# A change to a kernel

A Trainium2 kernel in Tile. Each change is traced through the code before it is run; then its result is given, and at the end why.

## The inputs

From the reference program:

~~~python
D_MODEL = 2048
BATCH = 1
SEQ = 256
DEPTH = 1
MIX_WIDTH = D_MODEL
ATTN_WIDTH = MIX_WIDTH // 2
SSM_WIDTH = MIX_WIDTH - ATTN_WIDTH
HEAD_DIM = 64
N_Q_HEADS = ATTN_WIDTH // HEAD_DIM
KV_RATIO = 8
N_KV_HEADS = N_Q_HEADS // KV_RATIO
KV_DIM = N_KV_HEADS * HEAD_DIM
WINDOW = 128
SSM_GROUP = 16
N_SSM_GROUPS = SSM_WIDTH // SSM_GROUP
STATE = 64
IN_COLS = ATTN_WIDTH + 2 * KV_DIM + SSM_WIDTH
D_FF = ((8 * D_MODEL // 3 + 255) // 256) * 256
CONV_WIDTH = 3
EPS = 1e-6
NEG = -1e30
kernel_name = "hybrid_swa_s5_convffn_sandwich_adaln"
_drawn_inputs = setup_inputs
def setup_inputs(seed: int = 0) -> dict:
    key = jax.random.key(seed)
    ks = jax.random.split(key, 32)
    nrm = jax.random.normal
    G, P, H = N_SSM_GROUPS, STATE, SSM_GROUP
    return {
        "x": nrm(ks[0], (BATCH, SEQ, D_MODEL), jnp.float32),
        "c": nrm(ks[1], (BATCH, D_MODEL), jnp.float32),
        "w_ada": nrm(ks[2], (DEPTH, D_MODEL, 6 * D_MODEL), jnp.float32) * (0.5 * D_MODEL ** -0.5),
        "b_ada": nrm(ks[3], (DEPTH, 6 * D_MODEL), jnp.float32) * 0.02,
        "g_pre_mix": 1.0 + 0.1 * nrm(ks[4], (DEPTH, D_MODEL), jnp.float32),
        "g_post_mix": 1.0 + 0.1 * nrm(ks[5], (DEPTH, D_MODEL), jnp.float32),
        "w_in": nrm(ks[6], (DEPTH, D_MODEL, IN_COLS), jnp.float32) * D_MODEL ** -0.5,
        "attn_sinks": nrm(ks[7], (DEPTH, N_Q_HEADS), jnp.float32),
        "lam_re": -0.5 + 0.01 * nrm(ks[8], (DEPTH, G, P), jnp.float32),
        "lam_im": jnp.pi * jnp.arange(P, dtype=jnp.float32)[None, None, :]
                  + 0.01 * nrm(ks[9], (DEPTH, G, P), jnp.float32),
        "log_step": jax.random.uniform(ks[10], (DEPTH, G), jnp.float32,
                                       minval=math.log(1e-3), maxval=math.log(1e-1)),
        "ssm_b_re": nrm(ks[11], (DEPTH, G, P, H), jnp.float32) * (2 * H) ** -0.5,
        "ssm_b_im": nrm(ks[12], (DEPTH, G, P, H), jnp.float32) * (2 * H) ** -0.5,
        "ssm_c_re": nrm(ks[13], (DEPTH, G, H, P), jnp.float32) * 0.5,
        "ssm_c_im": nrm(ks[14], (DEPTH, G, H, P), jnp.float32) * 0.5,
        "ssm_d": nrm(ks[15], (DEPTH, G, H), jnp.float32),
        "w_glu": nrm(ks[16], (DEPTH, SSM_WIDTH, SSM_WIDTH), jnp.float32) * SSM_WIDTH ** -0.5,
        "g_attn_out": 1.0 + 0.1 * nrm(ks[17], (DEPTH, ATTN_WIDTH), jnp.float32),
        "g_ssm_out": 1.0 + 0.1 * nrm(ks[18], (DEPTH, SSM_WIDTH), jnp.float32),
        "w_out": nrm(ks[19], (DEPTH, MIX_WIDTH, D_MODEL), jnp.float32) * MIX_WIDTH ** -0.5,
        "g_pre_ffn": 1.0 + 0.1 * nrm(ks[20], (DEPTH, D_MODEL), jnp.float32),
        "g_post_ffn": 1.0 + 0.1 * nrm(ks[21], (DEPTH, D_MODEL), jnp.float32),
        "w_up": nrm(ks[22], (DEPTH, D_MODEL, 2 * D_FF), jnp.float32) * D_MODEL ** -0.5,
        "conv_w": nrm(ks[23], (DEPTH, CONV_WIDTH, 2 * D_FF), jnp.float32) * CONV_WIDTH ** -0.5,
        "conv_b": nrm(ks[24], (DEPTH, 2 * D_FF), jnp.float32) * 0.01,
        "w_down": nrm(ks[25], (DEPTH, D_FF, D_MODEL), jnp.float32) * D_FF ** -0.5,
    }
def setup_inputs(seed=0):
    import zlib
    import numpy as np
    out = dict(_drawn_inputs(seed))
    spreads = {}
    factors = {'attn_sinks': 3.227, 'lam_re': 8.0, 'conv_b': 7.389}
    for name, (base, spread) in spreads.items():
        noise = np.random.default_rng([zlib.crc32(name.encode()), seed]).standard_normal(out[name].shape)
        drawn = base * np.exp(spread * noise) if base else spread * noise
        out[name] = __import__('jax').numpy.asarray(drawn.astype(out[name].dtype))
    for name, factor in factors.items():
        out[name] = (out[name] * factor).astype(out[name].dtype)
    return out
~~~

## The kernel

This version passes the check below. Parts that the changes do not touch are left out, as marked.

~~~python
import math
from contextlib import ExitStack
import concourse.bass as bass
import concourse.tile as tile
from concourse import mybir
from concourse._compat import with_exitstack
F32 = mybir.dt.float32
F32R = mybir.dt.float32r
AF = mybir.ActivationFunctionType
ALU = mybir.AluOpType
AX = mybir.AxisListType
PSUM = bass.MemoryType.PSUM
DRAM = bass.MemoryType.DRAM
P = 128
D = 2048
KD = D // P
S = 256
FF = 5632
KF = FF // P
HD = 64
T = 8
NC = S // T
NQ = 32
SH = 16
EPS = 1e-6
NEG = -1e30
LATE = 11
DV = (2, 3)
MAGIC = 12582912.0
TWO_PI = 2.0 * math.pi
TP1 = 6.28125
# ... lines 32 to 42 stand in the diff
               ("g_attn", 8), ("g_ssm", 8), ("sinks", 16), ("lam_re", 32), ("lam_im", 32), ("log_step", 32)):
    C1[_n] = (_off, _w)
    _off += _w
C1W = _off
C1A = C1["lam_re"][0]
def dap(ap, offset, dims):
    return bass.AP(tensor=ap.tensor, offset=ap.offset + offset, ap=[list(d) for d in dims])
@with_exitstack
def decoder_layer(ctx: ExitStack, tc: tile.TileContext, i, out):
    nc = tc.nc
    ctx.enter_context(tc.manual_schedule(engines={mybir.EngineType.SP}))
    V, A, G, PE = nc.vector, nc.scalar, nc.gpsimd, nc.tensor
# ... lines 55 to 67 left out
    const = ctx.enter_context(tc.tile_pool(name="const", bufs=1, reuse_waits="tile"))
    rawp = ctx.enter_context(tc.tile_pool(name="rawp", bufs=6, reuse_waits="tile"))
    keep = ctx.enter_context(tc.tile_pool(name="keep", bufs=1, reuse_waits="tile"))
    dram = ctx.enter_context(tc.tile_pool(name="dram", bufs=1, space=DRAM))
    psum = ctx.enter_context(tc.tile_pool(name="psum", bufs=1, space=PSUM))
    def bank(b, name):
        return psum.tile([P, 512], F32, tag=f"b{b}", name=name)
    cnt = [0]
    def raw(src, cols, name, q=None):
        cnt[0] += 1
        t = rawp.tile([P, 2048], F32, tag="raw", name=f"{name}_{cnt[0]}")
        (q or nc.sync).dma_start(t[:, :cols], src)
        return t
    c1 = const.tile([P, C1A], F32, name="c1")
    nc.sync.dma_start(c1, i["consts"][:, :C1A])
    def col(name):
        o_, w_ = C1[name]
        return c1[:, o_:o_ + w_]
    ident = col("ident")
# ... lines 87 to 92 left out
    stat = const.tile([P, 64], F32, name="stat")
    neg_half = const.tile([P, 2], F32, name="neg_half")
    V.memset(neg_half, -0.5)
    ones = const.tile([P, 32], F32, name="ones")
    V.memset(ones, 1.0)
    sel = const.tile([P, 1], F32, name="sel")
    V.reduce_sum(sel, ident[:, ::32], axis=AX.X)
    csil = const.tile([P, KD], F32, name="csil")
    A.activation(csil, col("cT"), AF.Exp, scale=-1.0)
    V.tensor_scalar_add(csil, csil, 1.0)
    V.reciprocal(csil, csil)
    V.tensor_mul(csil, csil, col("cT"))
    s0 = ExitStack()
    s0.enter_context(tc.manual_schedule(engines={mybir.EngineType.Pool}))
# ... lines 107 to 113 stand in the diff
    bp1 = const.tile([P, 6 * KD], F32, name="bp1")
# ... lines 115 to 128 stand in the diff
    def rstd_of(dst, sums, width, n):
        V.tensor_scalar(dst, sums, 1.0 / n, EPS, ALU.mult, ALU.add)
        G.tensor_tensor(dst, dst, neg_half[:, :width], ALU.pow)
    def act_scale(dst, src, s_):
        A.activation(dst, src, AF.Copy, scale=s_)
    act = ctx.enter_context(tc.tile_pool(name="act", bufs=1, reuse_waits="tile"))
    s1 = ExitStack()
    s1p = ExitStack()
    p1 = s1.enter_context(tc.tile_pool(name="p1", bufs=1, reuse_waits="tile"))
    p2b = s1.enter_context(tc.tile_pool(name="p2b", bufs=1, reuse_waits="tile"))
    p2 = s1p.enter_context(tc.tile_pool(name="p2", bufs=1, reuse_waits="tile", side="right"))
    hT = [act.tile([P, 8, S], F32, tag=f"A{j}", name=f"hT{j}") for j in range(2)]
    xsq = p1.tile([P, 2, D], F32, tag="Z0", name="xsq")
    czd = p2.tile([P, 2048], F32, tag="X", name="czd")
    rbc = czd[:, 1664:1664 + S]
    for tt in range(2):
        V.tensor_tensor_reduce(xsq[:, tt], x0[:, tt], x0[:, tt], 1.0, 0.0, ALU.mult, ALU.add, accum_out=stat[:, tt:tt + 1])
    t1 = p1.tile([P, 4096], F32, tag="Z1", name="t1")
# ... lines 147 to 160 left out
    G.tensor_tensor(edt, e_col, log_dt, ALU.pow)
    rstd_of(stat[:, 2:4], stat[:, 0:2], 2, D)
    for tt in range(2):
        for k in range(0, KD, 4):
            ps = bank(4 + (k // 4) % 2, "ps_xt")
            for kk in range(4):
                PE.transpose(ps[:, kk * P:(kk + 1) * P], x0[:, tt, (k + kk) * P:(k + kk + 1) * P], ident)
            A.copy(hT[k // 8][:, k % 8:k % 8 + 4, tt * P:(tt + 1) * P], ps.rearrange("p (a b) -> p a b", a=4))
    def norm_rows(dst, r, ps):
        for tt in range(2):
            diag = xsq[:, 0, tt * P:(tt + 1) * P]
# ... lines 172 to 183 stand in the diff
    ld_win(0)
    ld_ada(1)
    b_in = tmp1(2, NQ, SH)
    nc.sync.dma_start(b_in, i["ssm_b"])
    b_re, b_im = b_in[:, 0], b_in[:, 1]
    mag, ang, nn, rr, ab, sn, cs = (tmp1(NQ) for _ in range(7))
    dt = edt
    V.tensor_mul(mag, lr, dt)
    G.tensor_tensor(mag, e_col, mag, ALU.pow)
# ... lines 193 to 204 left out
    A.activation(cs, ab, AF.Sin, scale=-1.0, bias=half_pi)
# ... lines 206 to 225 left out
    den, t0, am1, fr, fi = (tmp1(NQ) for _ in range(5))
# ... lines 227 to 271 left out
        ps = bank(7, "ps_wt")
# ... lines 273 to 278 left out
    bd = p2b.tile([P, 2, NQ, 2 * SH], F32, tag="V", name="bd")
    G.memset(bd, 0.0)
    dd = p2.tile([P, 2, 3 * P], F32, tag="s", name="dd", bufs=2)[:, 0, :P].rearrange("p (a b) -> p a b", a=T)
    G.dma_start(dd, i["d_diag"])
    mask = p2.tile([P, 2 * P], F32, name="mask")
    G.dma_start(mask, i["mask"])
    c_in = czd[:, 0:1024].rearrange("p (a b c) -> p a b c", a=2, b=NQ)
    ztmp = czd[:, 1152:1664].rearrange("p (a b c) -> p a b c", a=QN, b=T)
    ld_win(1)
    nc.sync.dma_start(c_in, i["ssm_c"])
    Z = []
    def z_chunk(qc, e=G, ztmp=ztmp):
        if qc == 0:
            Z.extend(p1.tile([P, NQ, T, SH], F32, tag=f"Z{r}", name=f"Z{r}") for r in range(2))
        qs = slice(qc * QN, (qc + 1) * QN)
        pr, pi, pn = (pw[r][:, qs, :T] for r in range(3))
# ... lines 295 to 302 stand in the diff
    def ld_winb(k4):
        wb[k4] = raw(i["w_in_b"][k4], 2048, "winb")
    def proj_a(k, cts):
        hk = hT[k // 8][:, k % 8]
# ... lines 307 to 341 stand in the diff
        for k in range(-1, KD):
            n = k + 1
            if n == 2:
                sv = ExitStack()
                sv.enter_context(tc.manual_schedule(engines={mybir.EngineType.DVE}))
            turn = W_AT.index(k) if k in W_AT else None
            if 1 < n < KD:
# ... lines 349 to 363 stand in the diff
                    w_turn(turn, 0)
                proj_a(k, range(8, 11))
                if turn is not None:
                    w_turn(turn, 1)
                proj_a(k, range(11, 14))
            if n == 2:
                sc_re, sc_im, sc_t = a8[0][:, :, 0], a8[1][:, :, 1], a8[1][:, :, 0]
                G.tensor_copy(sc_re[:, :, 0], pw[0][:, :, T])
                G.tensor_copy(sc_im[:, :, 0], pw[1][:, :, T])
                for m in (1, 2, 4):
                    t = sc_t[:, :, :m]
                    sr = sc_re[:, :, m - 1:m].to_broadcast([P, NQ, m])
                    si = sc_im[:, :, m - 1:m].to_broadcast([P, NQ, m])
                    zr, zi = sc_re[:, :, :m], sc_im[:, :, :m]
                    orr, oi = sc_re[:, :, m:2 * m], sc_im[:, :, m:2 * m]
                    G.tensor_mul(orr, zr, sr)
                    G.tensor_mul(t, zi, si)
                    G.tensor_sub(orr, orr, t)
                    G.tensor_mul(oi, zr, si)
                    G.tensor_mul(t, zi, sr)
                    G.tensor_add(oi, oi, t)
                G.tensor_copy(a8[0][:, :, 1], sc_re)
                G.tensor_scalar_mul(a8[1][:, :, 0], sc_im, -1.0)
            if n in W_AT:
                w_chunk(W_AT.index(n), V)
            if n == W_AT[-1] + 1:
                for g2 in range(2):
                    A.copy(bd[g2 * HD:(g2 + 1) * HD, :, :, g2 * SH:(g2 + 1) * SH], bb[g2 * HD:(g2 + 1) * HD])
                kd = p1.tile([P, P, T], F32, tag="bb", name="kd")
                ztmp2 = kd[:, :P // 2].rearrange("p (a b c) d -> p a b (c d)", a=QN, b=T)
            if n in Z_AT:
                z_chunk(Z_AT.index(n), V, ztmp2)
# ... lines 396 to 404 stand in the diff
        row = dram.tile(list(src.shape), F32, name=f"row_{cnt[0]}")
        nc.gpsimd.dma_start(row, src)
        return row
# ... lines 408 to 414 stand in the diff
    def proj_held(acc, held, tt, n):
        tk = slice(tt * P, (tt + 1) * P)
        half, n2 = n // 2, n % 2
        for _, kk, nk, hi, lo, wh, wl, of in held:
            if of == half:
                for a_, b_, last in ((hi, wh, False), (hi, wl, False), (lo, wh, True)):
                    PE.matmul(acc[tt * 4 + n], lhsT=a_[:, tk], rhs=b_[:, n2 * 512:(n2 + 1) * 512],
                              start=False, stop=(kk == nk - 1 and last))
    def proj_tokens(acc, kk, nk, hi, lo, wh, wl, half, tts=(0, 1)):
        for tt in tts:
            tk = slice(tt * P, (tt + 1) * P)
            for a_, b_, first, last in ((hi, wh, True, False), (hi, wl, False, False), (lo, wh, False, True)):
                for n2 in range(2):
                    PE.matmul(acc[tt * 4 + half * 2 + n2], lhsT=a_[:, tk], rhs=b_[:, n2 * 512:(n2 + 1) * 512],
                              start=(kk == 0 and first), stop=(kk == nk - 1 and last))
    s1m = ExitStack()
    s1m.enter_context(tc.manual_schedule(engines={mybir.EngineType.PE}))
# ... lines 432 to 446 stand in the diff
        pairs.append((ps[:, 2 * P:2 * P + 2], part, vec * KD + m))
    def cols():
        res, part, o = pairs.pop(0)
        ada_cols(part, 2, res)
        A.copy(ada[:, o:o + 2], res)
    accB = []
    def mm_winb(k4, kk):
        if k4 + kk == 0:
            accB.extend(bank(b, f"accB{b}") for b in (5, 6))
        wt = wb[k4]
        k = 4 * k4 + kk
        for ct in range(4):
            PE.matmul(accB[ct // 2][:, (ct % 2) * S:(ct % 2 + 1) * S], lhsT=wt[:, kk * 512 + ct * P:kk * 512 + (ct + 1) * P],
                      rhs=hT[k // 8][:, k % 8], start=(k == 0 and ct % 2 == 0), stop=(k == KD - 1), skip_group_check=True)
    uT = act.tile([P, 2, T, 4, NC], F32, tag="B0", name="uT")
    ud = dram.tile([2, T, SH, 8, 4 * NC], F32, name="ud")
    U = act.tile([P, 2, 8, 4, NC], F32, tag="B1", name="U")
    for b in range(4):
        m4 = 2 * b % 4
        (A.copy if b % 2 == 0 else V.tensor_copy)(
            uT[:, b // 2, ::-1, m4:m4 + 2].rearrange("p j m c -> p m j c"), accA[b].rearrange("p (m c j) -> p m j c", m=2, j=T))
# ... lines 468 to 471 left out
    kT = p2.tile([P, S], F32, name="kT")
    vT = p2.tile([P, 3 * P], F32, tag="pT", name="vT", bufs=2)[:, :S]
    A.copy(kT, accA[4][:, :S])
    A.copy(vT, accA[4][:, S:])
    qT = p2.tile([P, 8, S], F32, tag="X", name="qT")
    def q_tiles(b, e):
        e(qT[:, 2 * b:2 * b + 2].rearrange("p a b -> p (a b)"), (accA[5], accA[6], *accB)[b])
    q_tiles(0, V.tensor_copy)
# ... lines 480 to 493 stand in the diff
            for r in range(2):
                for q4 in range(4):
                    q = (half * 4 + q8) * 4 + q4
                    PE.matmul(ps[q4 * 32:(q4 + 1) * 32, q8 * P:(q8 + 1) * P], lhsT=bd[:, r, q],
                              rhs=Z[r][:, q].rearrange("p a b -> p (a b)"), start=(r == 0), stop=(r == 1),
# ... lines 499 to 511 stand in the diff
    def v_bank(vb):
        ps = bank((2, 3, 4, 7)[vb], "ps_v")
        for b4 in range(4):
            for q4 in range(4):
                q, g2 = vb * 8 + (b4 // 2) * 4 + q4, b4 % 2
                PE.matmul(ps[32 * q4:32 * q4 + 32, b4 * P:(b4 + 1) * P], lhsT=u_of(2 * q + g2),
                          rhs=W[:, q, :, g2 * HD:(g2 + 1) * HD], start=True, stop=True, tile_position=(0, 32 * q4),
                          skip_group_check=True)
        V.tensor_copy(vt(vb).rearrange("p (q r) (g s) -> p q r g s", q=2, g=2),
                      ps.rearrange("p (q g r s) -> p q r g s", q=2, g=2, r=2))
    def v_turn(vb):
        if vb == 0:
            Vs.append(p2b.tile([P, NQ, 2, NC], F32, tag="V", name="Vs"))
        ps = bank((2, 3, 4, 7)[vb], "ps_vtr")
# ... lines 526 to 532 left out
    def scan(n):
        XB = Vs[0].rearrange("p q r (b i) -> p q r b i", b=NB)
        for st in range(steps[0], steps[0] + n):
            if st < NI - 1:
                i_ = st + 1
                s1_, s2_ = st1[:, :, :, :NB], st2[:, :, :, :NB]
                V.tensor_mul(s1_, XB[:, :, :, :, i_ - 1], a8[0][:, :, :, :1].to_broadcast([P, NQ, 2, NB]))
                V.tensor_mul(s2_, XB[:, :, ::-1, :, i_ - 1], a8[1][:, :, :, :1].to_broadcast([P, NQ, 2, NB]))
                V.tensor_add(s1_, s1_, XB[:, :, :, :, i_])
                V.tensor_add(XB[:, :, :, :, i_], s1_, s2_)
            else:
                b_ = st - NI + 2
                c_ = XB[:, :, :, b_ - 1, NI - 1:NI]
                V.tensor_mul(st1, a8[0], c_.to_broadcast([P, NQ, 2, NI]))
                V.tensor_mul(st2, a8[1], c_[:, :, ::-1].to_broadcast([P, NQ, 2, NI]))
                V.tensor_add(st1, st1, st2)
                V.tensor_add(XB[:, :, :, b_], XB[:, :, :, b_], st1)
        steps[0] += n
    X2 = []
    CH = NC // 2
    def x2_half(ch):
        if ch == 0:
            X2.extend(act.tile([P, NQ // 2, 2, 2, NC], F32, tag=t, name=f"X2{t}") for t in ("A0", "B0"))
            for half in range(2):
                G.memset(X2[half], 0.0)
        c0 = max(ch * CH, 1)
        for half in range(2):
            for g2 in range(2):
                rows = slice(g2 * HD, (g2 + 1) * HD)
                (V.tensor_copy if ch and g2 else A.copy)(
                    X2[half][rows, :, :, g2, c0:(ch + 1) * CH],
                    Vs[0][rows, half * 16:half * 16 + 16, :, c0 - 1:(ch + 1) * CH - 1])
    M = []
    def toeplitz():
# ... lines 567 to 573 stand in the diff
        pss[hp] = [bank(((0, 1), (5, 6))[hp > 3 and hp % 2][h2], "ps_s") for h2 in range(2)]
        for qs, ks, os_ in ((slice(0, P), slice(0, P), slice(0, P)), (slice(P, S), slice(0, S), slice(P, 3 * P))):
            for h2 in range(2):
                rows = slice(h2 * HD, (h2 + 1) * HD)
                PE.matmul(pss[hp][h2][:, os_], lhsT=qT[rows, hp, qs], rhs=kT[rows, ks], start=True, stop=True,
                          tile_position=(h2 * HD, 0), skip_group_check=True)
    def att_max(hp):
        if hp > 1 and hp % 3 == 2:
            s_ = prob[hp] = p1.tile([P, 2, 3 * P], F32, tag="bb", name="s_")
        else:
            s_ = prob[hp] = p2.tile([P, 2, 3 * P], F32, tag="s", name="s_", bufs=2)
        st = ast[:, hp]
        for h2 in range(2):
            sink = col("sinks")[:, hp + 8 * h2:hp + 8 * h2 + 1]
            for b, bs in ((0, slice(0, P)), (1, slice(P, 3 * P))):
# ... lines 589 to 595 left out
    def att_norm(hp):
        st, s_ = ast[:, hp], prob[hp]
        V.tensor_add(st[:, :, 2:4], st[:, :, 2:4], st[:, :, 4:6])
        V.reciprocal(st[:, :, 2:4], st[:, :, 2:4])
        for h2 in range(2):
            for b, bs in ((0, slice(0, P)), (1, slice(P, 3 * P))):
                V.tensor_scalar_mul(s_[:, h2, bs], s_[:, h2, bs], st[:, h2, 2 + b:3 + b])
    def pv(hp, heads=(0, 1)):
        s_ = prob[hp]
        pT = pts.setdefault(hp, [])
        for h2 in heads:
            psp = bank((4, 3 if hp < 4 else 4 if hp < 6 else 6)[h2], "ps_p")
            for b in range(3):
                PE.transpose(psp[:, b * P:(b + 1) * P], s_[:, h2, b * P:(b + 1) * P], ident)
            pT.append(p2.tile([P, 3 * P], F32, tag="pT", name="pT", bufs=2))
            A.copy(pT[h2], psp[:, :3 * P])
    def att_out(hp):
        pT = pts.pop(hp)
        o = bank(7, "ps_o")
        for tk, kt, pb, first, last in ((slice(0, P), 0, 0, True, True), (slice(P, S), 0, 1, True, False),
                                        (slice(P, S), 1, 2, False, True)):
            for h2 in range(2):
                rows = slice(h2 * HD, (h2 + 1) * HD)
                PE.matmul(o[rows, tk], lhsT=vtok[:, kt, rows], rhs=pT[h2][:, pb * P:(pb + 1) * P], start=first, stop=last,
                          tile_position=(0, h2 * HD), skip_group_check=True)
        A.copy(qT[:, hp], o[:, :S])
    zys = []
    psy = {}
    def y_mu(yb, n4s=range(4)):
        if yb not in psy:
            psy[yb] = bank((2, 3)[yb % 2], "ps_y")
        for n4 in n4s:
            for g4 in range(4):
                g = 4 * (yb * 4 + n4) + g4
                PE.matmul(psy[yb][32 * g4:32 * g4 + 32, n4 * P:(n4 + 1) * P], lhsT=u_of(g), rhs=M[0][:, g % 8, :, g // 8], start=(n4 == 0),
                          stop=False, tile_position=(0, 32 * g4), skip_group_check=True)
    def y_cx(yb, n4s=range(4)):
        if yb == 0 and n4s[0] == 0:
            zys.append(p2b.tile([P, 2, T, 8, SH], F32, tag="V", name="zy"))
        ps = psy[yb]
        for n4 in n4s:
            n = yb * 4 + n4
            cs_ = slice(n4 * P, (n4 + 1) * P)
            for r in range(2):
                for q2 in range(2):
                    q = 2 * n + q2
                    PE.matmul(ps[HD * q2:HD * q2 + HD, cs_], lhsT=X2[q // 16][:, q % 16, r].rearrange("p a b -> p (a b)"),
                              rhs=Z[r][:, q].rearrange("p a b -> p (a b)"), start=False, stop=(r == 1),
                              tile_position=(0, HD * q2), skip_group_check=True)
    def y_block(yb, n4s=range(4)):
        y_mu(yb, n4s)
        y_cx(yb, n4s)
    def y_out(yb):
        ps = psy.pop(yb)
        n8 = (yb % 2) * 4
        V.tensor_copy(zys[0][:, yb // 2, :, n8:n8 + 4].rearrange("p j n h -> p n j h"),
                      ps.rearrange("p (n j h) -> p n j h", n=4, j=T))
    zTs = []
    def z_part(n):
        if n == 0:
            zTs.append(act.tile([P, 2, 4, NC, T], F32, tag="A1", name="zT"))
        zT = zTs[0]
        ps = bank(n % 2, "ps_z")
        for jj in range(4):
# ... lines 660 to 668 stand in the diff
            third.append(p2.tile([P, 2, 3 * P], F32, tag="s", name="s_sq", bufs=2).rearrange("p a b -> p (a b)"))
        sq_sum, scr = third[0][:, :S], third[0][:, S:2 * S]
        if m == 0:
            G.tensor_mul(sq_sum, qT[:, m], qT[:, m])
        else:
            G.tensor_mul(scr, qT[:, m], qT[:, m])
            G.tensor_add(sq_sum, sq_sum, scr)
    mh = [None, None]
    ml = [None, None]
    def sum_rows(ps, sq, m=0, first=None, last=None):
        first = m == 0 if first is None else first
        last = m == 7 if last is None else last
        for tt in range(2):
            PE.matmul(ps[:, tt:tt + 1], lhsT=sq[:, tt * P:(tt + 1) * P], rhs=ones[:, :1], start=(first and tt == 0),
                      stop=last, skip_group_check=True)
    def att_highs(m0, m1):
        if m0 == 0:
            mh[0] = [pz.tile([P, S], F32R, tag=f"mh{m}", name="mh0") for m in range(8)]
        for m in range(m0, m1):
            A.activation(mh[0][m], qT[:, m], AF.Copy, scale=col("g_attn")[:, m:m + 1])
    def att_lows(m0, m1):
        if m0 == 0:
            ml[0] = act.tile([P, 8, S], F32R, tag="A0", name="ml0")
        for m in range(m0, m1):
            V.scalar_tensor_tensor(ml[0][:, m], qT[:, m], col("g_attn")[:, m:m + 1], mh[0][m].bitcast(F32), ALU.mult,
                                   ALU.subtract)
    def B(k4, *kks):
        for kk in kks:
# ... lines 697 to 709 stand in the diff
    pv(0)
    B(0, 2)
# ... lines 712 to 802 stand in the diff
    att_out(4)
    att_norm(6)
# ... lines 805 to 821 stand in the diff
    s2 = ExitStack()
    hilo = ctx.enter_context(tc.tile_pool(name="hilo", bufs=5, reuse_waits="tile"))
    hilox = s2.enter_context(tc.tile_pool(name="hilox", bufs=3, reuse_waits="tile"))
    pz = s2.enter_context(tc.tile_pool(name="pz", bufs=1, reuse_waits="tile"))
    nhl = [0]
    def hl(src, name, last=False, e="av"):
# ... lines 828 to 831 left out
        split(h, l, src, e)
        return h, l
    outs_, out_w = [], {}
    def ld_out():
        outs_.append(raw(i["w_out"][len(outs_)], 2048, "wout"))
    def out_hl(n):
        out_w[n // 2, n % 2] = hl(outs_[n // 2][:, (n % 2) * 1024:(n % 2 + 1) * 1024], "wout")
    ssm = act.tile([P, 8, S], F32, tag="B1", name="ssm")
    nrm = const.tile([P, 4, 2], F32, name="nrm")
    psg = {}
    def glu_mm(ct, ks=range(8)):
        if ct not in psg:
            psg[ct] = bank((0, 4, 2, 3)[ct % 4], "ps_g")
# ... lines 845 to 852 stand in the diff
    att_out(6)
    glu_mm(1)
# ... lines 855 to 872 stand in the diff
        if ct < 4:
            att_highs(2 * ct, 2 * ct + 2)
            att_lows(2 * ct, 2 * ct + 2)
        if ct == 4:
            psq_a = bank(1, "psq_a")
# ... lines 878 to 882 left out
        A.activation(sqs[ct], ssm[:, ct], AF.Square)
        if 0 < ct < 7:
            G.tensor_add(sqs[0], sqs[0], sqs[ct])
        for n in ((0,), (1, 2), (3,))[ct - 5] if ct > 4 else ():
            out_hl(n)
    p3 = s2.enter_context(tc.tile_pool(name="p3", bufs=1, reuse_waits="tile"))
    TAIL = 3
    acc = [bank(b, f"mix{b}") for b in range(6)]
    held = []
# ... lines 892 to 908 left out
    for tt in range(2):
        diags.append(p3.tile([P, P], F32, tag="diag", name="diag", bufs=2))
        V.tensor_scalar_mul(diags[tt], ident, nrm[:, 3, tt:tt + 1])
    out_proj(2, 0)
    ps = bank(6, "r_ssm")
# ... lines 914 to 923 left out
    def ssm_half(m):
        for mm in (m, m + 1):
            V.scalar_tensor_tensor(ssm[:, mm], ssm[:, mm], col("g_ssm")[:, mm:mm + 1], r_ssm, ALU.mult, ALU.mult)
            mh[1].append(pz.tile([P, S], F32R, tag=f"mh{mm}", name="mh1"))
            split(mh[1][mm], ml[1][:, mm], ssm[:, mm])
    G1 = None
    nw = 9
    for k in range(3, KD):
        while len(outs_) < min(k + 3, KD):
            ld_out()
            if late_ada:
                ld()
        while nw < min(2 * k + 6, 2 * KD):
            out_hl(nw)
            nw += 1
        out_proj(k, 0)
        out_proj(k, 1)
        if 3 < k < 8:
# ... lines 942 to 948 stand in the diff
            V.tensor_add(g1c, ada[:, GT_M * KD:(GT_M + 1) * KD], bp1[:, GT_M * KD:(GT_M + 1) * KD])
            V.tensor_mul(g1c, g1c, col("g_post_mix"))
            G1 = []
        elif G1 is not None and len(G1) == 0 and k > 6:
            G1 = [dram.tile([P, KD], F32, name="g1_row")]
            nc.sync.dma_start(G1[0], g1c)
        elif G1 is not None and len(G1) == 1:
            G1.append(p3.tile([P, D], F32, name="G1"))
            nc.sync.dma_start(G1[1], dap(G1[0], 0, [[0, P], [1, D]]))
    G1 = G1[1]
    ld(len(late_ada))
    while ada_in:
        do()
    V.tensor_add(scale[:, 1], ada[:, SC_F * KD:(SC_F + 1) * KD], bp1[:, SC_F * KD:(SC_F + 1) * KD])
    V.tensor_mul(scale[:, 1], scale[:, 1], col("g_pre_ffn"))
# ... lines 964 to 978 left out
    def add_bank(tt, n, prod, dst, o):
        sl = slice(n * 512, (n + 1) * 512)
        V.scalar_tensor_tensor(dst[:, tt, sl], prod[:, sl], stat[:, o + 5:o + 6], x1[:, tt, sl], ALU.mult, ALU.add)
    def finish_rows(pool, tt, acc, Gr, dst, o, eps, store):
        cnt[0] += 1
        prod = rawp.tile([P, D], F32, tag="raw", name=f"prod_{cnt[0]}")
# ... lines 985 to 990 left out
        for n in range(4):
            if n < DV[tt]:
                add_bank(tt, n, prod, dst, o)
            else:
                sl = slice(n * 512, (n + 1) * 512)
# ... lines 996 to 1001 left out
    prods = [rawp.tile([P, D], F32, tag="raw", name=f"prod{tt}") for tt in range(2)]
# ... lines 1003 to 1005 left out
        for kk in range(4):
# ... lines 1007 to 1016 left out
    def up_mm(f, vg, parts):
        ps = bank((2 * f + vg) % 6, "ps_u")
        for half in range(2):
            wh, wl = parts[half]
            for k in range(8):
                kk, ks = half * 8 + k, slice(k * P, (k + 1) * P)
# ... lines 1023 to 1088 left out
    ps = bank(6, "ps_rn")
# ... lines 1090 to 1094 left out
    p4 = ctx.enter_context(tc.tile_pool(name="p4", bufs=1, reuse_waits="tile"))
    rbc = p4.tile([P, S], F32, name="rbc")
    A.copy(rbc, ps[:, :S])
    s1m.close()
    V, A, G = free
# ... lines 1100 to 1108 left out
    def up_tile(f, vg, y):
        n_ = 2 * f + vg + 2
        if 2 < n_ < 2 * KF:
            ups.append(hl_up(n_ // 2, n_ % 2))
        ps = up_mm(f, vg, ups.pop(0)) if f else early[vg]
        u = p4.tile([P, S], F32, tag=f"y{vg}", name="u", bufs=3)
        A.copy(u, ps[:, S:])
        V.tensor_add(u, u, ps[:, :S])
        if f < LATE:
            V.tensor_mul(u, u, rbc)
        w_ = cw[:, vg, f]
        A.activation(y, u[:, :S], AF.Identity, scale=w_[:, 2:3], bias=w_[:, 3:4])
        V.scalar_tensor_tensor(y[:, 1:], u[:, :S - 1], w_[:, 1:2], y[:, 1:], ALU.mult, ALU.add)
        V.scalar_tensor_tensor(y[:, 2:], u[:, :S - 2], w_[:, 0:1], y[:, 2:], ALU.mult, ALU.add)
    def norm_h2(m):
        t = ffa[:, LATE + m]
        h, l = h2_of(m)
        V.tensor_add(t, h.bitcast(F32), l.bitcast(F32))
# ... lines 1127 to 1133 stand in the diff
    def shift_cols(part, res, m):
        ada_cols(part, 2, res)
        o = SH_F * KD + m
        V.tensor_add(shift[:, 1, m:m + 2], res, col("bT")[:, o:o + 2])
    def add_shift():
        for m in range(KD):
            h, l = h2_of(m)
            t, s_ = ffa[:, LATE + m], shift[:, 1, m:m + 1]
            A.activation(h, t, AF.Identity, bias=s_)
            V.scalar_tensor_tensor(l, t, s_, h.bitcast(F32), ALU.add, ALU.subtract)
    def late_sum(n):
        f, vg = LATE - 1 - n // 2, n % 2
        t = raw(i["w_up_t"][f, vg], 2048, "wupt")
        V.tensor_tensor_reduce(t, t, shbc[0], 1.0, 0.0, ALU.mult, ALU.add, accum_out=rlate[:, vg, f:f + 1])
# ... lines 1148 to 1155 left out
    for f in range(KF):
        if f == LATE:
            add_shift()
        for vg in range(2):
# ... lines 1160 to 1167 left out
            if n < 2 * LATE:
# ... lines 1169 to 1172 left out
                elif n < KD:
                    shift_cols(*shp)
                    if n == KD - 1:
# ... lines 1176 to 1179 left out
                        shbc.append(row_bcast(to_row(shr), keep.tile([P, D], F32, tag="cbc", name="shbc")))
# ... lines 1181 to 1189 left out
    held = []
# ... lines 1191 to 1199 left out
            G2 = row_bcast(to_row(g2c), act.tile([P, D], F32, tag="A0", name="G2"))
# ... lines 1201 to 1215 left out
def _layout(x, c, w_ada, b_ada, g_pre_mix, g_post_mix, w_in, attn_sinks, lam_re, lam_im, log_step, ssm_b_re, ssm_b_im,
# ... lines 1217 to 1221 left out
    def cols(v):
        return v.reshape(-1, P).T
    def rows(v):
        return v.reshape(P, KD)
    def state(v):
        return v.reshape(NQ, 2, HD).transpose(1, 2, 0).reshape(P, NQ)
    pair = np.concatenate([np.concatenate([np.arange(HD) + h * HD for h in (m, m + 8)]) for m in range(8)])
    feat = np.arange(1024).reshape(8, 8, SH).transpose(0, 2, 1).reshape(-1)
    zfeat = (np.arange(2)[:, None, None, None] * 32 + np.arange(4)[None, :, None, None]
             + np.arange(8)[None, None, :, None] * 4) * SH + np.arange(SH)
    zfeat = zfeat.reshape(-1)
    parts = {
        "cT": c[0].reshape(P, KD), "ident": np.eye(P, dtype=f32),
        "bT": np.concatenate([(rows if v in (GT_M, GT_F) else cols)(b_ada[0][v * D:(v + 1) * D]) for v in range(6)], axis=1),
        "g_pre_mix": cols(g_pre_mix[0]),
        "g_pre_ffn": cols(g_pre_ffn[0]), "g_post_mix": rows(g_post_mix[0]), "g_post_ffn": rows(g_post_ffn[0]), "g_attn": cols(g_attn_out[0][pair]),
        "g_ssm": cols(g_ssm_out[0][zfeat]), "sinks": np.broadcast_to(attn_sinks[0][None], (P, 16)),
        "lam_re": state(lam_re[0]), "lam_im": state(lam_im[0]),
        "log_step": state(np.broadcast_to(log_step[0][:, None], (64, HD))),
# ... lines 1241 to 1252 stand in the diff
    a["w_in_a"] = np.concatenate([wu, wk, wv, wq[:, :512]], axis=1).reshape(KD, P, 1792)
    def state4(v):
        return v.reshape(NQ, 2, HD, SH).transpose(1, 2, 0, 3).reshape(P, 1, NQ, SH)
    a["ssm_b"] = np.concatenate([state4(v) for v in (ssm_b_re[0], ssm_b_im[0])], axis=1)
    a["ssm_c"] = np.concatenate([state4(v.transpose(0, 2, 1)) for v in (ssm_c_re[0], ssm_c_im[0])], axis=1)
    d = np.zeros((64, SH, SH), f32)
    d[:, np.arange(SH), np.arange(SH)] = ssm_d[0]
    a["d_diag"] = d.reshape(T, P, SH).transpose(1, 0, 2)
    a["w_in_b"] = wq[:, 512:].reshape(4, 4, P, 512).transpose(0, 2, 1, 3).reshape(4, P, 2048)
    qi, kj = np.arange(P)[:, None], np.arange(P)[None, :]
    own, prev = np.where(kj <= qi, 0.0, NEG), np.where(kj > qi, 0.0, NEG)
    a["mask"] = np.concatenate([prev, own], axis=1).astype(f32)
    wg = w_glu[0][zfeat][:, zfeat]
    a["w_glu"] = wg.reshape(8, P, 4, 2, P).transpose(2, 1, 3, 0, 4).reshape(4, P, 2048)
    rows = np.concatenate([pair, 1024 + zfeat])
# ... lines 1268 to 1288 left out
~~~

## The check

Each version is built for the chip and then run in the instruction-level simulator with its race detector on. The run must end, and the outputs must be finite and agree with the reference within bounds. A version can fail by a data race, a semaphore race, a deadlock, NaN or inf, wrong values, a read of memory that it has not written, or a refusal by the build. The simulator fills memory that was never written with NaN and refuses most reads of bytes that still belong to an earlier tile. Tile gives a tile its slot at its first write; tiles of one tag take their slots in the order in which the code first writes them, while other ready work may be reordered; a deadlock over slots is found when the kernel is built. The race detector takes semaphore waits and drains, with what follows from them, as order. Queue order serves between TensorE's matmuls and transposes, except in the row-tile case below; on another engine it does not order a compute instruction's write after an earlier compute instruction's read, whatever the distance. It also counts as data races, when nothing orders them, two engines on one PSUM bank and 32-partition quadrant, reads included; two matmuls from different row tiles of one tiling mode into one bank and quadrant; and two Pool instructions in which different Q7 cores both read or both write the same 16 partitions, the cores being counted from each operand's start partition. A wait on an engine's compute instruction covers its earlier compute instructions. Most reads of SBUF or PSUM bytes last written under another tensor's name are refused, padding included.

## Change 1, to the kernel above

~~~diff
--- before.py
+++ after.py
@@ -32,11 +32,9 @@
 TP2 = 0.0019350051879882812
 TP3 = TWO_PI - TP1 - TP2
 SH_M, SC_M, GT_M, SH_F, SC_F, GT_F = range(6)
-PAIRS = [((SC_M, m), (SH_M, m)) for m in range(KD)]
-PAIRS += [((v, m), (v, m + 1)) for v, n in ((GT_M, KD), (SC_F, 4), (SH_F, KD)) for m in range(0, n, 2)]
-PAIR = {p: n for n, p in enumerate(PAIRS)}
-SINGLES = [(v, m) for v in (SC_F, GT_F) for m in range(KD) if not any((v, m) in p for p in PAIRS)]
-SINGLE = {g: n for n, g in enumerate(SINGLES)}
+W_AT = (2, 3, 4, 5, 6, 7, 8, 9)
+Z_AT = (10, 11, 12, 13, 14)
+ON_PE = {(v, m) for v, n in ((SH_M, KD), (GT_M, 10), (SH_F, KD)) for m in range(n)} | {(SC_M, m) for m in (0, 1, *Z_AT)}
 C1 = {}
 _off = 0
 for _n, _w in (("cT", 16), ("ident", 128), ("bT", 96), ("g_pre_mix", 16), ("g_pre_ffn", 16), ("g_post_mix", 16), ("g_post_ffn", 16),
@@ -107,7 +105,7 @@
     after = []
     ada = const.tile([P, 6 * KD], F32, name="ada")
     def ada_granule(vec, m, cbc):
-        return ada_sum(vec, m, raw(i["w_ada"][SINGLE[vec, m]], 2048, f"ada{vec}"), cbc)
+        return ada_sum(vec, m, raw(i["w_ada"][vec, m], 2048, f"ada{vec}"), cbc)
     def ada_sum(vec, m, t, cbc):
         dst = ada[:, vec * KD + m:vec * KD + m + 1]
         return nc.vector.tensor_tensor_reduce(t, t, cbc, 1.0, 0.0, ALU.mult, ALU.add, accum_out=dst)
@@ -115,14 +113,13 @@
     V.tensor_scalar_add(bp1, col("bT"), 1.0)
     shift = const.tile([P, 2, KD], F32, name="shift")
     scale = const.tile([P, 2, KD], F32, name="scale")
-    def ld_pair(*p):
-        return [raw(i["w_adap"][PAIR[p], hh], 2048, f"ada{p[0][0]}") for hh in range(2)]
     def ada_mm(ts, ps):
-        for kc in range(KD):
-            j = kc % 4
-            PE.matmul(ps[32 * j:32 * j + 32, :2 * P], lhsT=csil[:, kc:kc + 1].to_broadcast([P, 32]),
-                      rhs=ts[kc // 8][:, kc % 8 * 2 * P:(kc % 8 + 1) * 2 * P], start=(kc < 4), stop=(kc >= KD - 4),
-                      tile_position=(0, 32 * j), skip_group_check=True)
+        for v, t in enumerate(ts):
+            for kc in range(KD):
+                j = kc % 4
+                PE.matmul(ps[32 * j:32 * j + 32, v * P:(v + 1) * P], lhsT=csil[:, kc:kc + 1].to_broadcast([P, 32]),
+                          rhs=t[:, kc * P:(kc + 1) * P], start=(kc < 4), stop=(kc >= KD - 4), tile_position=(0, 32 * j),
+                          skip_group_check=True)
     def ada_cols(part, n, dst):
         for v in range(n):
             PE.matmul(dst[:, v:v + 1], lhsT=part[:, v * P:(v + 1) * P], rhs=sel, start=True, stop=True, skip_group_check=True)
@@ -172,12 +169,23 @@
             V.tensor_scalar_mul(diag, ident, r[:, tt:tt + 1])
             PE.matmul(ps[:, tt * P:(tt + 1) * P], lhsT=ones[:, :1].to_broadcast([P, P]), rhs=diag, start=True, stop=True)
         A.copy(dst, ps[:, :S])
-    norm_rows(rbc, stat[:, 2:4], bank(7, "ps_rn"))
+    norm_rows(rbc, stat[:, 2:4], bank(6, "ps_rn"))
+    x_place = keep.tile([P, 2, D], F32, tag="x", name="x_place")
+    kdz = x_place[:, 0]
+    cbc = [x_place[:, 1]]
+    cdiag = xsq[:, 1]
+    for kc in range(KD):
+        A.activation(cdiag[:, kc * P:(kc + 1) * P], ident, AF.Copy, scale=csil[:, kc:kc + 1])
+    def c_part(n):
+        ps, sl = bank(7, "ps_c"), slice(n * 512, (n + 1) * 512)
+        PE.matmul(ps, lhsT=ones[:, :1].to_broadcast([P, P]), rhs=cdiag[:, sl], start=True, stop=True)
+        A.copy(cbc[0][:, sl], ps)
     KZ = (T - 1) * SH * T
-    kdd = dram.tile([P, KZ + P * T], F32, name="kdd")
-    adaA, winA = {}, {}
+    md = dram.tile([T, P, P * T], F32, name="md")
+    scA, shA, winA = {}, {}, {}
     def ld_ada(k):
-        adaA[k] = ld_pair((SC_M, k), (SH_M, k))
+        scA[k] = raw(i["w_ada"][SC_M, k], 2048, "scm")
+        shA[k] = raw(i["w_ada"][SH_M, k], 2048, "shm")
     def ld_win(k):
         winA[k] = raw(i["w_in_a"][k], 1792, "win")
     ld_ada(0)
@@ -295,8 +303,6 @@
         cr_, ci_ = c_in[:, 0, qs], c_in[:, 1, qs]
         cmul(Z[0][:, qs], bp(pr), bp(pi), bm(cr_), bm(ci_), ALU.subtract, ztmp, e)
         cmul(Z[1][:, qs], bp(pn), bp(pr), bm(cr_), bm(ci_), ALU.subtract, ztmp, e)
-    W_AT = (2, 3, 4, 5, 6, 7, 8, 9)
-    Z_AT = (10, 11, 12, 13, 14)
     Z_AT_G = (10, 11, 12)
     accA = [bank(b, f"accA{b}") for b in range(7)]
     wb = {}
@@ -307,35 +313,52 @@
         for ct in cts:
             PE.matmul(accA[ct // 2][:, (ct % 2) * S:(ct % 2 + 1) * S], lhsT=winA[k][:, ct * P:(ct + 1) * P], rhs=hk,
                       start=(k == 0 and ct % 2 == 0), stop=(k == KD - 1), skip_group_check=True)
-    late_ada = [g for g in SINGLES if g[0] == SC_F]
-    late_pairs = [p for p in PAIRS if p[0][0] == GT_M or p[0] in ((SC_F, 0), (SC_F, 2))]
+    late_ada = [(v, m) for v in (GT_M, SC_F) for m in range(KD) if (v, m) not in ON_PE]
+    late_pairs = [(GT_M, m) for m in range(KD) if (GT_M, m) in ON_PE]
     ada_in, pair_in = [], []
     def ld(n=1):
         for vec, m in late_ada[:n]:
-            ada_in.append((vec, m, raw(i["w_ada"][SINGLE[vec, m]], 2048, f"ada{vec}")))
+            ada_in.append((vec, m, raw(i["w_ada"][vec, m], 2048, f"ada{vec}")))
         del late_ada[:n]
     def ldp():
-        p = late_pairs.pop(0)
-        pair_in.append((p[0], ld_pair(*p)))
+        for vec, m in late_pairs[:2]:
+            pair_in.append((vec, m, raw(i["w_ada"][vec, m], 2048, f"ada{vec}")))
+        del late_pairs[:2]
     scn = keep.tile([P, D], F32, tag="cbc", name="scn")
     a8 = [scn[:, r * 512:(r + 1) * 512].rearrange("p (q r i) -> p q r i", q=NQ, r=2) for r in range(2)]
     adap = {}
+    loads = "p d w p w p w d p d d w d p d d d d d g g g g d d".split()
+    def pump(n=1):
+        for what in loads[:n]:
+            {"w": lambda: ld_winb(len(wb)), "p": ldp, "d": ld, "g": ld_glu}[what]()
+        del loads[:n]
+    wg_ = []
+    def ld_glu():
+        wg_.append(raw(i["w_glu"][len(wg_)], 2048, "wglu"))
     def ada_part(n):
         ps = bank(7, "ps_ada")
-        ada_mm(adaA.pop(n), ps)
-        part = p2.tile([P, 3 * P], F32, tag="pT", name="part", bufs=2)[:, :2 * P]
+        sc, sh = scA.pop(n), shA.pop(n)
+        if (SC_M, n) in ON_PE:
+            ts = [sh, sc]
+        else:
+            ts = [sh]
+            ada_sum(SC_M, n, sc, cbc[0])
+        ada_mm(ts, ps)
+        w = len(ts) * P
+        part = p2.tile([P, 3 * P], F32, tag="pT", name="part", bufs=2)[:, :w]
         with tc.high_priority():
-            A.copy(part, ps[:, :2 * P])
-        adap[n] = ps, part
+            A.copy(part, ps[:, :w])
+        adap[n] = ps, part, len(ts)
     def h_col(n):
-        ps, part = adap.pop(n)
-        res = ps[:, 2 * P:2 * P + 2]
-        ada_cols(part, 2, res)
+        ps, part, nt = adap.pop(n)
+        res = ps[:, 2 * P:2 * P + nt]
+        ada_cols(part, nt, res)
         with tc.high_priority():
             hk = hT[n // 8][:, n % 8]
-            V.tensor_scalar(scale[:, 0, n:n + 1], res[:, 0:1], bp1[:, SC_M * KD + n:SC_M * KD + n + 1],
+            sc = res[:, 1:2] if nt > 1 else ada[:, SC_M * KD + n:SC_M * KD + n + 1]
+            V.tensor_scalar(scale[:, 0, n:n + 1], sc, bp1[:, SC_M * KD + n:SC_M * KD + n + 1],
                             col("g_pre_mix")[:, n:n + 1], ALU.add, ALU.mult)
-            V.tensor_add(shift[:, 0, n:n + 1], res[:, 1:2], col("bT")[:, SH_M * KD + n:SH_M * KD + n + 1])
+            V.tensor_add(shift[:, 0, n:n + 1], res[:, 0:1], col("bT")[:, SH_M * KD + n:SH_M * KD + n + 1])
             V.scalar_tensor_tensor(hk, hk, scale[:, 0, n:n + 1], rbc, ALU.mult, ALU.mult)
             A.activation(hk, hk, AF.Identity, bias=shift[:, 0, n:n + 1])
     with tc.manual_schedule(engines={mybir.EngineType.PE}):
@@ -349,15 +372,24 @@
                 ld_ada(n)
                 ld_win(n)
             if k == 0:
-                proj_a(k, range(9))
+                c_part(0)
+                proj_a(k, range(5))
+                c_part(1)
+                proj_a(k, range(5, 9))
+            elif k == 1:
+                c_part(3)
+                proj_a(k, range(2))
             if n < KD:
                 ada_part(n)
             if k > 0:
-                proj_a(k, range(5))
+                proj_a(k, range(2 if k == 1 else 0, 5))
             elif k == 0:
-                proj_a(k, range(9, 14))
+                proj_a(k, range(9, 13))
             if n < KD:
                 h_col(n)
+            if k == 0:
+                c_part(2)
+                proj_a(k, range(13, 14))
             if k > 0:
                 proj_a(k, range(5, 8))
                 if turn is not None:
@@ -396,9 +428,7 @@
             if n in Z_AT_G:
                 z_chunk(len(Z_AT) + Z_AT_G.index(n))
             if n == KD - 1:
-                ld_winb(0)
-                ldp()
-                ld_winb(1)
+                pump(4)
         sv.close()
     def to_row(src):
         cnt[0] += 1
@@ -408,7 +438,7 @@
     def row_bcast(row, dst):
         nc.gpsimd.dma_start(dst, dap(row, 0, [[0, P], [1, D]]))
         return dst
-    c_row = to_row(csil)
+    c_row = to_row(cbc[0][:1, :])
     def split(hi, lo, src, e="av"):
         (A.copy if e[0] == "a" else V.tensor_copy)(hi, src)
         (V if e[1] == "v" else G).tensor_sub(lo, src, hi.bitcast(F32))
@@ -432,15 +462,16 @@
     free = V, A, G
     V, A, G = (in_order(e) for e in free)
     after.extend((V, A, G))
-    cbc = []
     def do():
         after[0].no_earlier(ada_sum(*ada_in.pop(0), cbc[0]))
+        pump()
     parts = const.tile([P, 3, 2 * P], F32, tag="pw", name="parts")
     pairs, npair = [], [0]
     def pair():
-        (vec, m), ts = pair_in.pop(0)
+        (vec, m, t0), (_, _, t1) = pair_in.pop(0), pair_in.pop(0)
         ps = bank(7, "ps_ada")
-        ada_mm(ts, ps)
+        ada_mm((t0, t1), ps)
+        pump()
         part = parts[:, npair[0] % 3]
         npair[0] += 1
         A.copy(part, ps[:, :2 * P])
@@ -480,14 +511,12 @@
     q_tiles(1, A.copy)
     for half in range(2):
         nc.sync.dma_start(U[:, half].rearrange("p g m c -> p g (m c)"), ud[half].rearrange("j h g x -> (j h) g x"))
-    ldp()
     vtok = p2.tile([P, 2, P], F32, name="vtok")
     def v_tok():
         ps = bank(4, "ps_vt")
         for tt in range(2):
             PE.transpose(ps[:, tt * P:(tt + 1) * P], vT[:, tt * P:(tt + 1) * P], ident)
         A.copy(vtok.rearrange("p a b -> p (a b)"), ps[:, :2 * P])
-    kdz = []
     def k_half(half):
         ps = bank((7, 0)[half], "ps_k")
         for q8 in range(4):
@@ -499,13 +528,13 @@
                               tile_position=(0, 32 * q4), skip_group_check=True)
         hs = slice(half * 4, half * 4 + 4)
         if half == 0:
-            kdz.append(keep.tile([P, 2, D], F32, tag="x", name="kdz")[:, 0])
-            G.memset(kdz[0][:, :KZ], 0.0)
-        kk = kdz[0][:, KZ:KZ + P * T].rearrange("p (x o) -> p x o", o=T)
+            G.memset(kdz[:, :KZ], 0.0)
+        kk = kdz[:, KZ:KZ + P * T].rearrange("p (x o) -> p x o", o=T)
         A.copy(kk[:, :, hs].rearrange("p x o -> p o x"), ps.rearrange("p (o x) -> p o x", o=4))
         V.tensor_add(kk[:, :SH, hs], kk[:, :SH, hs], dd[:, hs].rearrange("p o x -> p x o"))
         if half:
-            nc.gpsimd.dma_start(kdd, kdz[0][:, :KZ + P * T])
+            for n in range(T):
+                nc.gpsimd.dma_start(md[n], kdz[:, n * SH * T:n * SH * T + P * T])
     Vs = []
     def vt(vb):
         return W[:, vb * 8:vb * 8 + 2].rearrange("p a b c -> p (a b) c")
@@ -567,7 +596,7 @@
         M.append(p1.tile([P, 8, P, 8], F32, tag="WM", name="M"))
         for g in range(8):
             nc.gpsimd.dma_start(M[0][:, g].rearrange("p x o -> p (x o)"),
-                                dap(kdd, g * SH * (KZ + P * T), [[SH * T, T], [KZ + P * T, SH], [1, P * T]]))
+                                dap(md, g * SH * P * T, [[P * P * T, T], [P * T, SH], [1, P * T]]))
     ast = p2.tile([P, 8, 2, 6], F32, name="ast")
     pss, prob, pts = {}, {}, {}
     def att_scores(hp):
@@ -660,9 +689,6 @@
             PE.transpose(ps[:, jj * P:(jj + 1) * P], zys[0][:, n // 2, (n % 2) * 4 + jj].rearrange("p a b -> p (a b)"), ident)
         A.activation(zT[:, n // 2, :, :, (n % 2) * 4:(n % 2) * 4 + 4].rearrange("p a c j -> p (a c) j"),
                      ps.rearrange("p (j m) -> p m j", j=4), AF.Gelu_apprx_tanh)
-    wg_ = []
-    def ld_glu():
-        wg_.append(raw(i["w_glu"][len(wg_)], 2048, "wglu"))
     third = []
     def att_square(m):
         if m == 0:
@@ -697,13 +723,14 @@
             mm_winb(k4, kk)
     k_half(0)
     att_scores(0)
+    B(0, 0)
+    pair()
     att_max(0)
-    B(0, 0)
     k_half(1)
     v_tok()
-    pair()
     B(0, 1)
     cols()
+    do()
     att_norm(0)
     for vb in range(4):
         v_bank(vb)
@@ -712,91 +739,82 @@
     for vb in range(4):
         v_turn(vb)
     toeplitz()
-    ld_winb(2)
     att_scores(1)
     att_max(1)
+    B(0, 3)
+    pump()
+    scan(2)
     pair()
-    B(0, 3)
-    scan(2)
+    att_out(0)
+    B(1, 0)
     cols()
-    ldp()
-    B(1, 0)
-    att_out(0)
     att_norm(1)
     scan(2)
     pv(1)
     att_scores(2)
     B(1, 1, 2)
-    ldp()
     att_max(2)
     scan(2)
-    pair()
     B(1, 3)
-    cols()
-    ld_winb(3)
-    B(2, 0)
+    pump()
     att_out(1)
     att_norm(2)
     scan(2)
-    B(2, 1)
+    B(2, 0)
     pv(2)
     att_scores(3)
-    ldp()
+    B(2, 1)
+    pair()
     att_max(3)
     scan(2)
-    pair()
     B(2, 2)
     cols()
+    att_out(2)
     B(2, 3)
-    att_out(2)
+    pump()
     att_norm(3)
     x2_half(0)
     x2_half(1)
-    cbc.append(row_bcast(c_row, keep.tile([P, D], F32, tag="cbc", name="cbc")))
-    ldp()
+    do()
+    pv(3)
+    y_mu(0)
+    B(3, 0)
     pair()
-    B(3, 0)
+    do()
+    B(3, 1)
     cols()
-    pv(3)
-    B(3, 1)
-    pair()
-    ldp()
+    y_mu(1)
     B(3, 2)
-    cols()
-    y_mu(0)
     att_out(3)
+    do()
     B(3, 3)
-    ldp()
-    pair()
-    q_tiles(2, A.copy)
-    q_tiles(3, V.tensor_copy)
+    pump()
     y_cx(0)
     y_out(0)
-    cols()
-    y_mu(1)
-    att_scores(4)
+    q_tiles(2, A.copy)
+    q_tiles(3, A.copy)
+    do()
     y_cx(1)
     y_out(1)
+    att_scores(4)
     att_scores(5)
+    pair()
     att_max(4)
-    ldp()
-    pair()
+    do()
     y_block(2, (0, 1))
+    cols()
     att_max(5)
-    cols()
     att_scores(6)
     att_norm(4)
     pv(4, (0,))
+    do()
     y_block(2, (2, 3))
     y_out(2)
     pv(4, (1,))
     att_norm(5)
-    ldp()
-    ld_glu()
-    pair()
+    do()
     z_part(0)
     y_block(3, (0, 1))
-    cols()
     att_max(6)
     att_scores(7)
     pv(5, (0,))
@@ -805,17 +823,14 @@
     z_part(1)
     y_block(3, (2, 3))
     y_out(3)
-    ld_glu()
+    do()
     att_max(7)
     pv(5, (1,))
-    pair()
-    ld_glu()
-    ld()
     zf = zTs[0].rearrange("p n m c j -> p (n m) (c j)")
     z_part(2)
-    cols()
+    att_norm(7)
+    do()
     z_part(3)
-    att_norm(7)
     pv(6)
     att_out(5)
     s1.close()
@@ -845,8 +860,6 @@
         for k in ks:
             PE.matmul(psg[ct][:, :S], lhsT=wg_[ct // 2][:, (ct % 2 * 8 + k) * P:(ct % 2 * 8 + k + 1) * P], rhs=zf[:, k],
                       start=(k == 0), stop=(k == 7))
-    ld_glu()
-    ld()
     glu_mm(0, range(4))
     pv(7)
     glu_mm(0, range(4, 8))
@@ -855,18 +868,17 @@
     att_out(7)
     psq = bank(7, "psq_s")
     sqs = {}
+    pump(2)
     for ct in range(8):
-        if ct > 1:
-            glu_mm(ct)
-        if ct in (1, 3, 5, 6, 7):
-            ld_out()
-        if ct in (1, 3):
-            ld()
+        if ct < 6:
+            glu_mm(ct + 2)
         sg = pz.tile([P, S], F32, tag="sg", name="sg", bufs=2)
         A.activation(sg, psg.pop(ct)[:, :S], AF.Sigmoid)
         V.tensor_mul(ssm[:, ct], sg, zf[:, ct])
-        if ct in (0, 1, 3, 4):
+        if ct < 2:
             do()
+        for _ in range((1, 1, 0, 1, 0, 2, 0, 0)[ct]):
+            ld_out()
         sqs[ct] = pz.tile([P, S], F32, tag="sq0" if ct == 0 else "sq", name="sqs", bufs=1 if ct == 0 else 2)
         for m in {0: (0, 1, 2), 1: (3, 4, 5), 2: (6, 7)}.get(ct, ()):
             att_square(m)
@@ -942,7 +954,7 @@
             ssm_half(2 * k - 8)
         if ada_in:
             do()
-        if k == 5:
+        if k == 13:
             x1 = ld_x("x1")
         if G1 is None:
             g1c = p3.tile([P, KD], F32, name="g1c")
@@ -1127,7 +1139,7 @@
         V.tensor_mul(t, t, rbc)
     def shift_pair(m):
         ps = bank(7, "ps_ada")
-        ada_mm(ld_pair((SH_F, m), (SH_F, m + 1)), ps)
+        ada_mm([raw(i["w_ada"][SH_F, m + v], 2048, "ada") for v in range(2)], ps)
         part = parts[:, m // 2 % 3]
         A.copy(part, ps[:, :2 * P])
         return part, ps[:, 2 * P:2 * P + 2], m
@@ -1241,12 +1253,13 @@
     }
     a["consts"] = np.concatenate([parts[n] for n in C1], axis=1)
     a["x"] = x[0].reshape(2, P, D).transpose(1, 0, 2)
-    def granule(v, m):
-        w = w_ada[0][:, v * D:(v + 1) * D]
-        return w[:, m::KD] if v in (GT_M, GT_F) else w[:, m * P:(m + 1) * P]
-    a["w_adap"] = np.array([np.concatenate([granule(*g).reshape(P, KD, P) for g in p], axis=2).reshape(P, 2, D).transpose(1, 0, 2)
-                            for p in PAIRS])
-    a["w_ada"] = np.array([granule(*g).T for g in SINGLES])
+    ga = []
+    for v in range(6):
+        for m in range(KD):
+            w = w_ada[0][:, v * D:(v + 1) * D]
+            w = (w[:, m::KD] if v in (GT_M, GT_F) else w[:, m * P:(m + 1) * P]).reshape(P, KD, P)
+            ga.append((w if (v, m) in ON_PE else w.transpose(2, 1, 0)).reshape(P, D))
+    a["w_ada"] = np.array(ga).reshape(6, KD, P, D)
     w = w_in[0]
     wq, wk, wv, wu = w[:, :1024][:, pair], w[:, 1024:1152], w[:, 1152:1280], w[:, 1280:]
     wu = wu[:, feat]
~~~

### Trace

1. Hunks in diff order.
   - Constants: `W_AT`, `Z_AT` moved up; `ON_PE` replaces `PAIRS`/`SINGLES`.
   - `ada_granule`, `ada_mm`: `w_ada` is indexed `[vec, m]`, with one [P, 2048] raw per granule.
   - `norm_rows` goes to bank 6. `x_place` (keep tag "x") holds `kdz` and `cbc`; `cdiag` is `xsq[:, 1]`; `c_part` uses bank 7.
   - `kdd` becomes `md`. `scA`/`shA` are raws.
   - `late_ada`, `late_pairs`, `loads`, `pump`, `ld_glu`, `ada_part`, `h_col` are rewritten.
   - The projection loop gets `c_part` calls; `pump(4)` replaces the loads at n = 15.
   - `c_row` comes from `cbc`; `do` and `pair` call `pump`; `k_half` and `toeplitz` use `md`.
   - The straight-line mixing schedule is reordered (`pair`, `cols`, `do`, `att_out`, `B`). The GLU loop changes, `x1` loads at k = 13, and `shift_pair` and the host layout follow.

2. Host layout against use. Is the feature order consistent? `w.reshape(P, KD, P)` puts feature p*16+kc at [p, kc, j]. For `ON_PE` the row is p and the column kc*128+j, and `ada_mm` reads `t[:, kc*P:(kc+1)*P]` with `csil[:, kc]`; these match. Otherwise `transpose(2, 1, 0)` gives row j, column kc*128+p. `cdiag[:, kc*P+q]` is ident times `csil[:, kc]`, so the ones-matmul leaves `csil[q, kc]` in column kc*128+q. The orders agree.

3. Is `cbc` complete before its first read? `SC_M` is off PE for m = 2..9 and 15. At k = 0 the code issues `c_part(0)`, `c_part(1)`, `ada_part(1)`, `h_col(1)`, `c_part(2)`; at k = 1 it issues `c_part(3)` before `ada_part(2)`. All 2048 columns precede the first `ada_sum`. Bank 7 passes in turn: `ada_part(0)`/`h_col(0)` at k = -1, two `c_part`, `ada_part(1)`/`h_col(1)`, `c_part(2)`, `c_part(3)`, `ada_part(2)`. No tile of b7 is written while an older one has a later access there. Bank 6 for `norm_rows` ends with `A.copy(dst, ...)` before `accA[6]` is written.

4. `h_col` swaps its columns: `ts = [sh, sc]`, so `res[:, 0:1]` is the shift and `res[:, 1:2]` the scale. For one part, `sc` is the `ada` column that `ada_sum` wrote. This agrees with the reads.

5. Load counts. `loads` has 25 tokens: 5 p, 4 w, 4 g, 12 d. `late_pairs` has 10 entries, five p's. `late_ada` has 6 + 16 = 22, of which 12 come by d. By hand:
   - `pump(4)` gives p d w p.
   - `pair` 1 pumps w1, the first `do` p, the pump after `B(0, 3)` w2, `pair` 2 d, the pump after `B(1, 3)` p.
   - `pair` 3 pumps d, `B(2, 3)` d, then `do` w3, before `B(3, 0)`.
   - `do` never finds `ada_in` empty; four g's are loaded by the `do` before `z_part(3)`; `pump(2)` takes the last two d's, consumed at ct 0 and 1.

   `wb` and `wg_` are present at each use.

6. Raw slots (6). After `pump(4)` the live tiles are win15 plus six; the seventh waits only on `proj_a(15)`, which does not wait on it. Later counts: 5, 6, 6, 5, 6, 5, and none goes above 6. These loads close.

7. `x1` at k = 13 takes tag "x" from `x_place`. Five `ld_out` calls precede the tail on the printed lines, so k = 3 brings the sixth, with one `ld` each; ten granules arrive at k = 3..12 and one `do` runs per k. Lines 892 to 908 are not printed; a load or two there would shift this a little, but `do` stands before `ld_x` within a trip. No fault is visible.

8. `pair`/`cols` against bank 7. `pair` takes `ps = bank(7, "ps_ada")` and appends `ps[:, 2 * P:2 * P + 2]`; `cols` later runs `ada_cols(part, 2, res)`, a PE write into that same tile, and then `A.copy(ada[:, o:o + 2], res)`. The tile therefore lives from `pair` to `cols`. What else uses b7 between each of them?
   - First: `att_max(0)`, `k_half(1)` (bank 0), `v_tok` (bank 4), `B(0, 1)` (5, 6), then `cols`. Clean; `att_max(0)` reads bank 0 before `k_half(1)` writes it.
   - Second, as it now reads: `pair()`, `att_out(0)`, `B(1, 0)`, `cols()`. `att_out` begins `o = bank(7, "ps_o")` and issues matmuls into `o`.
   - Third: `att_max(3)`, `scan`, `B(2, 2)`. Clean.
   - Fourth: `do`, `B(3, 1)`. Clean.
   - Fifth: `att_max(4)`, `do`, `y_block(2, (0, 1))` in bank 2. Clean.

9. Can the second case resolve? The psum pool has `bufs=1` and tag b7 has one slot. `ps_o` gets its slot at its first write, the first `PE.matmul(o[rows, tk], ...)` of `att_out(0)`. That write needs the release of `ps_ada`, which depends on all accessors, among them the two `ada_cols` matmuls and the `A.copy` inside the later `cols()`. Could PE run `ada_cols` ahead? `s1m.enter_context(tc.manual_schedule(engines={mybir.EngineType.PE}))` is open and closes only at `s1m.close()`, much later, so PE keeps the written order: `att_out(0)` matmuls, `B(1, 0)`, then `ada_cols`. The `att_out` matmul waits for `ada_cols`, and `ada_cols` stands behind it on the same queue. That is a cycle.

10. Does the old order have it too? There, `cols()` came before `ldp()`, `B(1, 0)` and `att_out(0)`, so `ps_ada` was finished before `ps_o` was written. The reorder creates the cycle. Nor do the two share a tile object: they are separate `psum.tile` calls under one tag, so no merging of accesses opens the slot.

11. Other changed places briefly. `md` holds T copies shifted by `n * SH * T` columns, the last ending at 896 + 1024 = 1920 of 2048, inside `kdz`; `toeplitz` reads `md` with partition stride P*T and T-stride P*P*T, matching the [T, P, P*T] shape. `c_row` is [1, 2048], read linearly by `row_bcast`.

12. Weighing: layout, counts and `cbc` hold on the printed lines. The b7 cycle depends on no timing; it follows from the trace order and PE's manual order, and it would be met when slots are assigned, before any value is computed. The forecast is a deadlock over the b7 slot at the second `pair`/`att_out(0)`/`cols`.

Verdict before the run: it deadlocks (chance of passing: 3 in 100).

### Result

The version deadlocked.

~~~text
DeadlockException: Deadlock detected!
Tile X2A0_1946 (needed by I-1948, InstMemset from kernel.py::58) is waiting for a slot of tag 'A0' of pool 'act' (bufs=1); all of that tag's slots are held by hT0_107.
Tile ps_o_1732 (needed by I-1733, InstMatmult from kernel.py::648) is waiting for a slot of tag 'b7' of pool 'psum' (bufs=1); all of that tag's slots are held by ps_ada_1696.
Tile ada2_62_1813 (needed by I-1814, InstDMACopy from kernel.py::77) is waiting for a slot of tag 'raw' of pool 'rawp' (bufs=6); all of that tag's slots are held by ada2_57_1532, ada2_58_1534, ada2_60_1729, ada2_61_1811, winb_56_1462, winb_59_1686.
If the tiles on a line above must be live at the same time, raise bufs= for their tag or give some of them another tag.
  line 1298, in kernel: with tile.TileContext(nc, schedule_with_timeline_sim=True) as tc:
~~~

## Trying a fix

Steps 8 to 10 found it: `ps_o_1732` is `att_out(0)`'s tile, and `ps_ada_1696` the second pair's, open until `cols()`. The lines for `X2A0_1946` and `ada2_62_1813` follow: `hT0_107` and `winb_56_1462` await B matmuls queued behind. `cols()` must precede `att_out(0)`.

~~~diff
--- before.py
+++ after.py
@@ -746,7 +746,7 @@
     scan(2)
     pair()
-    att_out(0)
     B(1, 0)
     cols()
+    att_out(0)
     att_norm(1)
     scan(2)
~~~

`B(1, 0)` writes banks 5 and 6 only, so `cols()` finishes `ps_ada` before `ps_o` needs b7. The other four pairs have no b7 tile inside. No load moves: at the pump after `B(1, 3)` the live raws are 57 to 62, six, once `winb_56` is done. `att_out(0)` still precedes `pv(1)`, which reuses the pT slots. The remaining risk is a value fault or race, or a left-out line, that the deadlock hid. Chance of passing: 86 in 100.

The patched version passed the check.

The pass confirms that ending `ps_ada` before `ps_o` is written clears the deadlock and that the forecast's hidden faults do not show in this check; the patched version was not run on a chip. It cures the fault. "`cols()` must precede `att_out(0)`" is too strong: by the same rule, `att_out(0)` could stand before `pair()`. Given up is only `att_out(0)`'s place inside the gap between `pair()` and `cols()`.

## Why change 1 failed

A tag with one slot gives it to a new tile only after every access to the old one, and an engine in manual order cannot bring a later access forward. The rule comes from `bufs=1`, from PE's `manual_schedule` and from the message. Before the change, `cols()` stood ahead of `att_out(0)`.

The build stops while the instructions are being ordered, so no program exists and nothing reaches a chip.

The trace in hindsight. The forecast was right, for the right cause. Steps 8 and 9 decided it: they listed the b7 users between each `pair()` and its `cols()` and found `att_out(0)` in the second gap only.

Recounts agree: 25 tokens in `loads` (5 p, 4 w, 12 d, 4 g), 22 entries in `late_ada`, raw counts 5, 6, 6, 5, 6, 5, and 896 + 1024 = 1920.

Step 6's limit holds; the raw line in the message appears only because B stops. Step 7 rested on left-out lines and said so. The patched version, with only `att_out(0)` moved, settles that the load counts, `cbc`, `md` and the `x1` load pass the check.

To carry over. When a change reorders calls on an engine in manual order, list for each single-slot tag the first and last access of every tile, deferred ones such as `cols()` included, and check that no other tile of the tag is first written in between where a later access to the older tile queues behind that write or depends on it.
